# A change to a kernel

A Trainium2 kernel in raw Bass. Each change is traced through the code before it is run; then its result is given, and at the end why.

## The inputs

From the reference program:

~~~python
D_MODEL = 1024
BATCH = 1
SEQ = 512
DEPTH = 1
GRID_W = 64
CTX_LEN = 256
D_HYENA = 512
HYENA_ORDER = 2
FILTER_EMB = 33
FILTER_WIDTH = 64
FILTER_TARGET = 1e-2
FAST_DECAY_PCT = 0.3
SLOW_DECAY_PCT = 1.5
N_HEADS = 4
HEAD_DIM = 64
D_ATTN = N_HEADS * 2 * HEAD_DIM
ROPE_BASE = 10000.0
Q_BLOCK = 128
D_FF = ((8 * D_MODEL + 3 * 256 - 1) // (3 * 256)) * 256
EPS = 1e-6
OFF_Q = (HYENA_ORDER + 1) * D_HYENA
OFF_K = OFF_Q + D_ATTN
OFF_V = OFF_K + D_ATTN
OFF_G = OFF_V + D_ATTN
N_COLS = OFF_G + 2 * D_MODEL
DEPTH_2 = 2
N_MIXERS = 2
CHUNK = 128
GMLP_WIDTH = 2 * D_MODEL
GMLP_GROUPS = 8
GMLP_GROUP_DIM = GMLP_WIDTH // GMLP_GROUPS
FOX_HEAD_DIM = 64
FOX_HEADS = D_MODEL // FOX_HEAD_DIM
FOX_WIDTH = FOX_HEADS * FOX_HEAD_DIM
D_FF_2 = 4 * D_MODEL
N_GMLP = (DEPTH_2 + 1) // 2
N_FOX = DEPTH_2 // 2
RMS_EPS = 1e-6
LN_EPS = 1e-5
_drawn_inputs = setup_inputs
def setup_inputs(seed=0):
    out = dict(first_inputs(seed))
    for name, value in second_inputs(seed + 1).items():
        if name != "x":
            out[name + "_2"] = value
    return out
def setup_inputs(seed=0):
    import zlib
    import numpy as np
    out = dict(_drawn_inputs(seed))
    spreads = {}
    factors = {'g_mix_post': 2.955,
     'g_ffn_post': 3.081,
     'hy_conv_b': 8.0,
     'hy_f_b1': 3.416,
     'hy_f_b2': 2.826,
     'hy_f_freq': 8.0,
     'lambda_q1': 8.0,
     'lambda_k1': 8.0,
     'lambda_q2': 3.493,
     'att_subln_g': 4.174,
     'gmlp_ln_g_2': 7.426,
     'gmlp_ln_b_2': 7.322,
     'fox_q_g_2': 8.0,
     'fox_k_g_2': 8.0,
     'mix_norm_g_2': 3.221}
    for name, (base, spread) in spreads.items():
        noise = np.random.default_rng([zlib.crc32(name.encode()), seed]).standard_normal(out[name].shape)
        drawn = base * np.exp(spread * noise) if base else spread * noise
        out[name] = __import__('jax').numpy.asarray(drawn.astype(out[name].dtype))
    for name, factor in factors.items():
        out[name] = (out[name] * factor).astype(out[name].dtype)
    return out
~~~

## The kernel

This version passes the check below. Parts that the changes do not touch are left out, as marked.

~~~python
import math
from contextlib import ExitStack
import concourse.bass as bass
from concourse import mybir
F32 = mybir.dt.float32
F32R = mybir.dt.float32r
ALU = mybir.AluOpType
ACT = mybir.ActivationFunctionType
AX = mybir.AxisListType
P = 128
D = 1024
KD = D // P
L = 512
NT = L // P
CTX = 256
NKEY = L + CTX
KT = NKEY // P
HEADS = 4
HY = 512
HC = HY // P
FF = 2816
FC = FF // P
EPS = 1e-6
LN_EPS = 1e-5
LAM_INIT = 0.2
MAGIC = 12582912.0
RING = 4
ADA_T = 48
PHASES = [("hyena", 12, 12), ("qkv", 12, 12), ("mix", 24, 32), ("wout", 8, 8), ("gateup", 44, 44),
# ... lines 30 to 33 left out
TB, CB = {}, {}
_t, _c = 0, RING
for _n, _nt, _nc in PHASES:
    TB[_n], CB[_n] = _t, _c
    _t += _nt
    _c += _nc
TILES = _t
COLS, NCOLS = {}, 0
# ... lines 42 to 47 left out
NORMS = ["mix_pre", "ctx", "mix_post", "ffn_pre", "ffn_post", "g_mix", "mlp0", "fox", "mlp1"]
def build(nc, a):
    ctx = ExitStack()
    with ctx:
        def sb(name, shape, dt=F32):
            return ctx.enter_context(nc.sbuf_tensor(name, shape, dt))
        def sem(name):
            return ctx.enter_context(nc.semaphore(name))
        def overlay(start, specs):
            with ExitStack() as s:
                if start:
                    s.enter_context(nc.sbuf_tensor(f"gap_{specs[0][0]}", [P, start // 4], F32))
                return [s.enter_context(nc.sbuf_tensor(n, sh, dt)) for n, sh, dt in specs]
        KB = 1024
# ... lines 62 to 71 left out
        blk64 = sb("blk64", [P, P])
        ident = sb("ident", [P, P])
        rot = sb("rot", [P, P])
        cmask = sb("cmask", [P, P])
        acol = sb("acol", [P, 64])
        small = sb("small", [P, 96])
        zcol = sb("zcol", [P, 1])
        epsc = sb("epsc", [P, 2])
        sq = [sb(f"sq{i}", [P, L]) for i in range(2)]
        tmp = [sb(f"tmp{i}", [P, L]) for i in range(2)]
        std = sb("std", [P, L])
        rstd = sb("rstd", [P, L])
        HB = 0
        BIG = 32 * KB
        hh, hl = overlay(HB, [("h_hi", [P, KD, L], F32R), ("h_lo", [P, KD, L], F32R)])
# ... lines 87 to 120 left out
        (foh, fol, wf, lf, cpos, cneg, fsq, frs, qa, ka, fvT, fvn, fsg, fp, fpT) = overlay(BIG, [
            ("fo_hi", [P, KD, L], F32R), ("fo_lo", [P, KD, L], F32R), ("wf", [P, KD, 16], F32),
            ("lf", [16, 4, L], F32), ("cpos", [16, L], F32), ("cneg", [16, L], F32),
            ("fsq", [P, 2, L], F32), ("frs", [P, L], F32),
            ("qa", [66, 2, L], F32), ("ka", [66, 2, L], F32), ("fvT", [P, L], F32), ("fvn", [P, NT, P], F32),
            ("fsg", [P, L], F32), ("fp", [P, 2, L], F32), ("fpT", [P, NT, L], F32)])
        with ExitStack() as s:
            bank = [s.enter_context(nc.psum_tensor(f"bank{i}", [P, L], F32)) for i in range(8)]
        acc, aux = bank[0:4], bank[4:8]
        with ExitStack() as s:
            sc0, sc1, trT = (s.enter_context(nc.psum_tensor(n, [P, 2 * L], F32)) for n in ("scores0", "scores1", "weightsT"))
        scores = [sc0, sc1]
        w_landed = [sem(f"w_landed{i}") for i in range(RING)]
        w_hi, w_lo, w_used, ada_used, c_free = (sem(n) for n in ("w_hi", "w_lo", "w_used", "ada_used", "c_free"))
        d_cols, d_filt, d_dft, d_att, d_x, d_ws, d_wf, d_c, d_crow, d_out, d_filt2 = (sem(n) for n in (
            "d_cols", "d_filt", "d_dft", "d_att", "d_x", "d_ws", "d_wf", "d_c", "d_crow", "d_out", "d_filt2"))
# ... lines 137 to 147 left out
        x_rd = sem("x_rd")
# ... lines 149 to 162 left out
        x_sq, x_ss, x_std, x_rs, x_qk, x_vt, x_vtr, x_vn, x_sg, x_s, x_mk, x_mx, x_p, x_rc, x_pn, x_pt, x_pe, x_o, x_og, x_hi, x_lo = (
            sem(n) for n in ("x_sq", "x_ss", "x_std", "x_rs", "x_qk", "x_vt", "x_vtr", "x_vn", "x_sg", "x_s", "x_mk",
                             "x_mx", "x_p", "x_rc", "x_pn", "x_pt", "x_pe", "x_o", "x_og", "x_hi", "x_lo"))
        def col(name, k=0, n=1, rows=P):
            return cols[0:rows, COLS[name] + k:COLS[name] + k + n]
        ACOL = {"mix_pre": 0, "ctx": 8, "mix_post": 16, "ffn_pre": 24, "ffn_post": 32}
        def adac(part, k, which=0):
            m = (part * KD + k) * 2 + which
            return ada[:, m:m + 1]
# ... lines 172 to 184 left out
        PRE = [n for n in NORMS if n not in ("mix_post", "ffn_post")]
        POST = ["mix_post", "ffn_post"]
        TAIL = "dn1b"
        block = ctx.enter_context(nc.Block())
        @block.sync
        def _(sp):
            sp.dma_start(cols[:], a["cols"]).then_inc(d_cols, 16)
            sp.dma_start(zT[:], a["zT"]).then_inc(d_filt, 16)
            sp.dma_start(fw1[:], a["fw1"]).then_inc(d_filt, 16)
            sp.dma_start(fw2[:], a["fw2"]).then_inc(d_filt, 16)
            sp.dma_start(fw3[:], a["fw3"]).then_inc(d_filt2, 16)
            sp.dma_start(dec[:], a["decay"]).then_inc(d_filt2, 16)
            sp.dma_start(hb[:], a["hbias"]).then_inc(d_filt2, 16)
            sp.dma_start(C0[:], a["dft"][0]).then_inc(d_filt2, 16)
            sp.dma_start(S0[:], a["dft"][1]).then_inc(d_filt2, 16)
            for s in range(RING):
                sp.dma_start(raw[s][:], a["w"][s:s + 1].rearrange("o p k n -> p (o k) n")).then_inc(w_landed[s], 16)
            with sp.Fori(1, ADA_T // RING) as i:
                for s in range(RING):
                    sp.wait_ge(ada_used, i * RING + (s - RING + 1))
                    sp.dma_start(raw[s][:], a["w"][bass.ds(i * RING + s, 1)].rearrange("o p k n -> p (o k) n")).then_inc(w_landed[s], 16)
            for s in range(RING):
                sp.wait_ge(ada_used, ADA_T - RING + s + 1)
                sp.dma_start(raw[s][:], a["w"][ADA_T + s:ADA_T + s + 1].rearrange("o p k n -> p (o k) n")).then_inc(w_landed[s], 16)
            with sp.Fori(1, TILES // RING) as i:
                for s in range(RING):
                    sp.wait_ge(w_lo, i * RING + (s - RING + 1))
                    sp.dma_start(raw[s][:], a["w"][bass.ds(i * RING + (s + ADA_T), 1)].rearrange("o p k n -> p (o k) n")).then_inc(w_landed[s], 16)
        @block.gpsimd
        def _(g):
# ... lines 215 to 236 left out
        def _(act):
            A = nc.scalar.activation
# ... lines 239 to 242 left out
            def one(ap):
                return ap.rearrange("p (o n) -> p o n", o=1)
            def hi_split(v, s, first=False):
                act.wait_ge(w_landed[s], v * 4 + (16 * (ADA_T // RING) + 16 - 4 * s))
                if not first:
                    act.wait_ge(w_used, v - (RING - 1))
                A(whi[s][:], raw[s][:], ACT.Copy).then_inc(w_hi, 1)
            def norm_act(name):
                n = NORMS.index(name)
                act.wait_ge(nm_sum, n * KD + KD)
                W = norm_of(name)[5]
                A(std[:, 0:W], aux[3][:, 0:W], ACT.Sqrt, bias=epsc[:, 0:1]).then_inc(nm_std, 1)
            def norm_apply_act(name):
                n = PRE.index(name)
                _, _, sh, hi_, _, W = norm_of(name)
                for k in range(KD):
                    act.wait_ge(nm_tmp, n * KD + k + 1)
                    A(hi_[:, k, :], tmp[k % 2][:, 0:W], ACT.Identity, bias=sh(k)).then_inc(h_hi, 1)
# ... lines 261 to 303 left out
            def v_natural(h):
                act.wait_ge(v_tr, h + 1)
                A(vN[:, h, 0:4, :], aux[2][:].rearrange("p (t n) -> p t n", t=4), ACT.Copy)
                A(vN[:, h, 4:6, :], aux[3][:, 0:CTX].rearrange("p (t n) -> p t n", t=2), ACT.Copy).then_inc(v_nat, 1)
# ... lines 308 to 411 left out
            def mlp_up(i, base, nbase):
                for s in range(RING):
                    v = i * RING + (base + s)
                    hi_split(v + 2, (s + 2) % RING)
                    act.wait_ge(w_used, v + 1)
                    A(sq[s % 2][:], acc[s][:], ACT.Relu).then_inc(c_free, 1)
                    act.wait_ge(m_rsq, i * RING + (nbase + s + 1))
                    A(mh[:, bass.ds(i * 4 + s, 1), :], tmp[s % 2][:].rearrange("p (o n) -> p o n", o=1), ACT.Copy).then_inc(m_rhi, 1)
            def mlp(layer, last):
                for half in range(2):
                    n = layer * 2 + half
                    with act.Fori(0, 4) as i:
                        mlp_up(i, TB[f"up{layer}{'ab'[half]}"], n * 16)
                    b = TB[f"dn{layer}{'ab'[half]}"]
                    for v in range(b, b + 16):
                        if v + 2 < TILES:
                            hi_split(v + 2, (v + 2) % RING)
# ... lines 429 to 432 left out
            norm_apply_act("fox")
            act.dma_start(wf[:], a["wf"]).then_inc(d_wf, 16)
            act.wait_ge(x_fl, 1)
            A(lf[:, 0, :], aux[0][0:16, :], ACT.Identity, bias=col("b_f", rows=16)).then_inc(x_lf, 1)
            act.wait_ge(x_lf, 1)
            A(lf[:, 1, :], lf[:, 0, :], ACT.Abs).then_inc(x_lf, 1)
            act.wait_ge(x_lf, 2)
            A(lf[:, 2, :], lf[:, 1, :], ACT.Exp, scale=-1.0).then_inc(x_lf, 1)
            act.wait_ge(x_lf, 3)
            A(lf[:, 1, :], lf[:, 2, :], ACT.Ln, bias=ones[0:16, 0:1]).then_inc(x_lf, 1)
            act.wait_ge(x_c, 2)
            act.dma_start(a["scratch"][0], cpos[:]).then_inc(d_c, 16)
            act.dma_start(a["scratch"][1], cneg[:]).then_inc(d_c, 16)
            act.wait_ge(d_c, 32)
            act.wait_ge(x_ini, 2)
            with act.Fori(0, 8) as i:
                for e in range(2):
                    act.dma_start(qa[65:66, e, :], a["scratch"][0, bass.ds(i * 2 + e, 1), :]).then_inc(d_crow, 16)
                    act.dma_start(ka[64:65, e, :], a["scratch"][1, bass.ds(i * 2 + e, 1), :]).then_inc(d_crow, 16)
                for s in range(RING):
                    v = i * RING + (TB["fox"] + s)
                    hi_split(v + 2, (s + 2) % RING)
                    act.wait_ge(w_used, v + 1)
                    if s < 2:
                        A(fsq[:, s, :], acc[s][:], ACT.Square).then_inc(x_sq, 1)
                        act.wait_ge(x_ss, i * 2 + (s + 1))
                        act.wait_ge(x_rs, i * 2 + s) if s else None
                        A(std[:], aux[3][:], ACT.Sqrt, bias=epsc[:, 0:1]).then_inc(x_std, 1)
                    elif s == 2:
                        A(fvT[:], acc[2][:], ACT.Copy).then_inc(x_vt, 1)
                        act.wait_ge(x_vtr, i + 1)
                        A(fvn[:], aux[3][:].rearrange("p (t n) -> p t n", t=NT), ACT.Copy).then_inc(x_vn, 1)
                    else:
                        A(fsg[:], acc[3][:], ACT.Sigmoid).then_inc(x_sg, 1)
                for e in range(2):
                    for qi in range(NT):
                        n = e * 4 + qi
                        W = (qi + 1) * P
                        act.wait_ge(x_mx, i * 8 + (n + 1))
                        A(fp[:, qi % 2, 0:W], aux[qi % 2][:, 0:W], ACT.Exp, bias=small[:, 40 + n:41 + n],
                          accum_out=small[:, 48 + n:49 + n]).then_inc(x_p, 1)
                        act.wait_ge(x_pt, i * 8 + (n + 1))
                        if qi == 0 and e == 1:
                            act.wait_ge(x_o, i * 2 + 1)
                        A(fpT[:, 0:qi + 1, qi * P:(qi + 1) * P], aux[2][:, 0:W].rearrange("p (t n) -> p t n", n=P), ACT.Copy).then_inc(x_pe, 1)
                act.wait_ge(x_og, i + 2)
                A(foh[:, bass.ds(i, 1), :], tmp[0][:].rearrange("p (o n) -> p o n", o=1), ACT.Copy).then_inc(x_hi, 1)
# ... lines 480 to 484 left out
            for k in range(KD):
                act.wait_ge(c_free, CB["dn1b"] + k + 1)
                act.dma_start(a["out"][:, k, :], xT[:, k, :]).then_inc(d_out, 16)
            act.wait_ge(d_out, 16 * KD)
        @block.tensor
        def _(pe):
            mm = nc.tensor.matmul
            def tile(v, s, bank_, xh, xl, blocks=8, start=True, stop=True, last=True, first_block=0, free=None):
                pe.wait_ge(w_lo, v + 1)
                if free is not None:
                    pe.wait_ge(c_free, free)
                for k in range(blocks):
                    b = first_block + k
                    m1 = mm(bank_, whi[s][:, b, :], xh[k], start=start and k == 0, stop=False)
                    mm(bank_, whi[s][:, b, :], xl[k], start=False, stop=False)
                    m1 = mm(bank_, wlo[s][:, b, :], xh[k], start=False, stop=stop and k == blocks - 1)
                if last:
                    m1.then_inc(w_used, 1)
            def chunks(t, n0, n1):
                return [t[:, k, :] for k in range(n0, n1)]
            def norm_pe(name):
                n = NORMS.index(name)
                W = norm_of(name)[5]
                for k in range(KD):
                    pe.wait_ge(nm_sq, n * KD + k + 1)
                    mm(aux[3][:, 0:W], ones_d[:], sq[k % 2][:, 0:W], start=k == 0, stop=k == KD - 1).then_inc(nm_sum, 1)
            H = (chunks(hh, 0, KD), chunks(hl, 0, KD))
            pe.wait_ge(d_filt, 48)
# ... lines 513 to 585 left out
            def rotate(u):
                pe.wait_ge(c_free, CB["qkv"] + u + 1)
                if u:
                    pe.wait_ge(q_done, u)
                mm(aux[2][:], rot[:], qe[:, u % 2, 0:L], start=True, stop=True).then_inc(q_rot, 1)
            def v_transposes(h):
                pe.wait_ge(c_free, CB["qkv"] + h + 9)
                pe.wait_ge(kv_ev, h + 5)
                if h == 0:
                    pe.wait_ge(q_done, 8)
                else:
                    pe.wait_ge(v_nat, h)
                for t in range(KT):
                    b = aux[2] if t < 4 else aux[3]
                    m1 = nc.tensor.transpose(b[:, (t % 4) * P:(t % 4 + 1) * P], qe[:, h % 2, t * P:(t + 1) * P], ident[:])
                m1.then_inc(v_tr, 1)
# ... lines 602 to 623 left out
                def score(qi):
                    for m in range(2):
                        n = (h * NT + qi) * 2 + m
                        if n >= 2:
                            pe.wait_ge(a_p, n - 1)
                        r = slice(64 * m, 64 * m + 64)
                        mm(scores[m][:, 0:L], qT[r, h, qi * P:(qi + 1) * P], kT[r, h, 0:L], start=True, stop=True)
                        mm(scores[m][:, L:NKEY], qT[r, h, qi * P:(qi + 1) * P], kT[r, h, L:NKEY], start=True, stop=True).then_inc(a_s, 1)
                def weights_t(qi):
                    n = h * NT + qi
                    pe.wait_ge(a_cm, n + 1)
                    if n:
                        pe.wait_ge(a_ev, n)
                    for t in range(KT):
                        m1 = nc.tensor.transpose(trT[:, t * P:(t + 1) * P], pp[:, qi % 2, 0, t * P:(t + 1) * P], ident[:])
                    m1.then_inc(a_tr, 1)
# ... lines 640 to 688 left out
            def g_in(first):
                with pe.Fori(0, 4) as i:
                    for s in range(4):
                        tile(i * 4 + (TB["g_in"] + first + s), s, acc[s][:], *H, free=i * 4 + (CB["g_in"] + first + s - 3))
# ... lines 693 to 704 left out
            def spatial(c):
                pe.wait_ge(gvn, c + 1)
                if c >= 4:
                    pe.wait_ge(gta, c - 3)
                for t in range(NT):
                    m1 = mm(acc[c % 4][:, t * P:(t + 1) * P], vn[:, c % 2, t * P:(t + 1) * P], wsT[:, c // 2, :], start=True, stop=True)
                m1.then_inc(gsp, 1)
# ... lines 712 to 723 left out
            def wide(name, xh, xl):
                with pe.Fori(0, 2) as i:
                    for cc in range(4):
                        for part in range(2):
                            tile(i * 8 + (TB[name] + 2 * cc + part), (2 * cc + part) % 4, acc[cc][:], chunks(xh, 8 * part, 8 * part + 8),
                                 chunks(xl, 8 * part, 8 * part + 8), start=part == 0, stop=part == 1,
                                 free=i * 4 + (CB[name] + cc - 3) if part == 0 else None)
            wide("g_out", ghi, glo)
            def mlp(layer):
                for half in range(2):
                    up, dn = f"up{layer}{'ab'[half]}", f"dn{layer}{'ab'[half]}"
                    pe.wait_ge(c_free, CB[up])
                    with pe.Fori(0, 4) as i:
                        for s in range(4):
                            tile(i * 4 + (TB[up] + s), s, acc[s][:], *H, free=i * 4 + (CB[up] + s - 3))
                    pe.wait_ge(c_free, CB[dn])
                    pe.wait_ge(m_rlo, 16 * (layer * 2 + half + 1))
                    wide(dn, mh, ml)
            norm_pe("mlp0")
# ... lines 743 to 745 left out
            pe.wait_ge(h_lo, 6 * KD)
            pe.wait_ge(d_wf, 16)
            for part in (hh, hl):
                for k in range(KD):
                    m1 = mm(aux[0][0:16, :], wf[:, k, :], part[:, k, :].bitcast(F32), start=part is hh and k == 0, stop=part is hl and k == KD - 1)
            m1.then_inc(x_fl, 1)
            pe.wait_ge(c_free, CB["fox"])
            pe.wait_ge(x_lf, 1)
            with pe.Fori(0, 8) as i:
                def project(s):
                    tile(i * 4 + (TB["fox"] + s), s, acc[s][:], *H, free=i * 4 + (CB["fox"] + s - 3))
                project(0)
                for s in range(2):
                    project(s + 1)
                    pe.wait_ge(x_sq, i * 2 + (s + 1))
                    if s == 0:
                        pe.wait_ge(x_og, i + 1)
                    else:
                        pe.wait_ge(x_std, i * 2 + 1)
                    mm(aux[3][:], blk64[:], fsq[:, s, :], start=True, stop=True).then_inc(x_ss, 1)
                project(3)
                pe.wait_ge(x_vt, i + 1)
                pe.wait_ge(x_std, i * 2 + 2)
                for t in range(NT):
                    m1 = nc.tensor.transpose(aux[3][:, t * P:(t + 1) * P], fvT[:, t * P:(t + 1) * P], ident[:])
                m1.then_inc(x_vtr, 1)
                pe.wait_ge(x_qk, i * 2 + 2)
                pe.wait_ge(d_crow, i * 64 + 64)
                def score(n):
                    e, qi = n // 4, n % 4
                    pe.wait_ge(x_p, i * 8 + (n + 7 if False else n - 1)) if n >= 2 else None
                    mm(aux[qi % 2][:, 0:(qi + 1) * P], qa[:, e, qi * P:(qi + 1) * P], ka[:, e, 0:(qi + 1) * P],
                       start=True, stop=True).then_inc(x_s, 1)
                def weights_t(n):
                    e, qi = n // 4, n % 4
                    pe.wait_ge(x_pn, i * 8 + (n + 1))
                    if n:
                        pe.wait_ge(x_pe, i * 8 + n)
                    for t in range(qi + 1):
                        m1 = nc.tensor.transpose(aux[2][:, t * P:(t + 1) * P], fp[:, qi % 2, t * P:(t + 1) * P], ident[:])
                    m1.then_inc(x_pt, 1)
                def out(e):
                    pe.wait_ge(x_pe, i * 8 + (4 * e + 4))
                    if e == 0:
                        pe.wait_ge(x_vn, i + 1)
                    r = slice(64 * e, 64 * e + 64)
                    for t in range(NT):
                        m1 = mm(aux[3][r, t * P:L], fvn[:, t, r], fpT[:, t, t * P:L], start=t == 0, stop=t == NT - 1)
                    m1.then_inc(x_o, 1)
                for n in range(8):
                    score(n)
                    if n:
                        weights_t(n - 1)
                    if n == 4:
                        out(0)
                weights_t(7)
                out(1)
            pe.wait_ge(c_free, CB["fox_out"])
            pe.wait_ge(x_lo, KD)
            with pe.Fori(0, 2) as i:
                for s in range(4):
# ... lines 807 to 811 left out
        def _(v):
            V = nc.vector
            TT = V.tensor_tensor
            STT = V.scalar_tensor_tensor
            step = [0]
            def then(ins):
                step[0] += 1
                ins.then_inc(v_step, 1)
                v.wait_ge(v_step, step[0])
            def one(ap):
                return ap.rearrange("p (o n) -> p o n", o=1)
            def norm_dve(name):
                n = NORMS.index(name)
                src, W = norm_of(name)[0], norm_of(name)[5]
                for k in range(KD):
                    if k >= 2:
                        v.wait_ge(nm_sum, n * KD + k - 1)
                    TT(sq[k % 2][:, 0:W], src[:, k, 0:W], src[:, k, 0:W], ALU.mult).then_inc(nm_sq, 1)
                v.wait_ge(nm_std, n + 1)
                then(V.reciprocal(rstd[:, 0:W], std[:, 0:W]))
            def norm_apply(name):
                n = PRE.index(name)
                src, g, sh, hi_, lo_, W = norm_of(name)
                def lo_of(k):
                    v.wait_ge(h_hi, n * KD + k + 1)
                    STT(out=lo_[:, k, :], in0=tmp[k % 2][:, 0:W], scalar=sh(k), in1=hi_[:, k, :].bitcast(F32), op0=ALU.add,
                        op1=ALU.subtract).then_inc(h_lo, 1)
                for k in range(KD):
                    if k >= 2:
                        lo_of(k - 2)
                        v.wait_ge(h_lo, n * KD + k - 1)
                    STT(out=tmp[k % 2][:, 0:W], in0=src[:, k, :], scalar=g(k), in1=rstd[:, 0:W], op0=ALU.mult, op1=ALU.mult).then_inc(nm_tmp, 1)
                lo_of(KD - 2)
                lo_of(KD - 1)
                v.wait_ge(h_lo, n * KD + KD)
            def residual(name):
                src, g = norm_of(name)[0:2]
                for k in range(KD):
                    then(STT(out=tmp[k % 2][:], in0=src[:, k, :], scalar=g(k), in1=rstd[:], op0=ALU.mult, op1=ALU.mult))
                    m1 = TT(xT[:, k, :], xT[:, k, :], tmp[k % 2][:], ALU.add)
                    if k == KD - 1:
                        then(m1)
# ... lines 854 to 911 left out
            def z_lo(c):
                v.wait_ge(hy_zhi, c + 1)
                TT(zlo[:, c, :], tmp[c % 2][:], zhi[:, c, :].bitcast(F32), ALU.subtract).then_inc(hy_zlo, 1)
# ... lines 915 to 983 left out
            def evacuate(name, dst, n_tiles, add=False):
                with v.Fori(0, 2) as i:
                    for s in range(4):
                        v.wait_ge(w_used, i * (4 * n_tiles) + (TB[name] + n_tiles * (s + 1)))
                        d = dst[:, bass.ds(i * 4 + s, 1), :]
                        if add:
                            TT(d, one(acc[s][:]), d, ALU.add).then_inc(c_free, 1)
                        else:
                            V.tensor_copy(d, one(acc[s][:])).then_inc(c_free, 1)
                v.wait_ge(c_free, CB[name] + 8)
# ... lines 994 to 1019 left out
            def g_lo(c):
                v.wait_ge(ghis, c + 1)
                TT(glo[:, c, :], gt[:, c % 2, 1, :], ghi[:, c, :].bitcast(F32), ALU.subtract).then_inc(glos, 1)
            for c in range(16):
# ... lines 1024 to 1026 left out
                TT(gt[:, c % 2, 0, :].rearrange("p (t n) -> p t n", n=P), acc[c % 4][:].rearrange("p (t n) -> p t n", n=P),
                   bsb[:, c // 2:c // 2 + 1, :].to_broadcast([P, NT, P]), ALU.add).then_inc(gta, 1)
                v.wait_ge(gta, c + 1)
                TT(gt[:, c % 2, 1, :], gt[:, c % 2, 0, :], guT[:, c, :], ALU.mult).then_inc(gtm, 1)
# ... lines 1031 to 1035 left out
            def mlp(layer):
                for half in range(2):
                    n = 16 * (layer * 2 + half)
                    with v.Fori(0, 4) as i:
                        for s in range(4):
                            v.wait_ge(c_free, i * 4 + (CB[f"up{layer}{'ab'[half]}"] + s + 1))
                            TT(tmp[s % 2][:], sq[s % 2][:], sq[s % 2][:], ALU.mult).then_inc(m_rsq, 1)
                            v.wait_ge(m_rhi, i * 4 + (n + s + 1))
                            TT(ml[:, bass.ds(i * 4 + s, 1), :], one(tmp[s % 2][:]), mh[:, bass.ds(i * 4 + s, 1), :].bitcast(F32),
                               ALU.subtract).then_inc(m_rlo, 1)
                    evacuate(f"dn{layer}{'ab'[half]}", xT, 2, add=True)
            mlp(0)
            V.memset(qa[64:66, :, :], 1.0).then_inc(x_ini, 1)
            V.memset(ka[64:66, :, :], 1.0).then_inc(x_ini, 1)
            norm_dve("fox")
            norm_apply("fox")
            v.wait_ge(x_lf, 4)
            then(V.memset(lf[:, 2, :], 1.0))
            then(STT(out=lf[:, 3, :], in0=lf[:, 0, :], scalar=0.0, in1=lf[:, 1, :], op0=ALU.min, op1=ALU.subtract))
            V.tensor_tensor_scan(cpos[:], lf[:, 2, :], lf[:, 3, :], 0.0, ALU.mult, ALU.add).then_inc(x_c, 1)
            v.wait_ge(x_c, 1)
            V.tensor_scalar(cneg[:], cpos[:], -1.0, None, ALU.mult).then_inc(x_c, 1)
            v.wait_ge(x_c, 2)
            V.memset(tmp[1][:, 0:1], 0.0).then_inc(x_og, 1)
            with v.Fori(0, 8) as i:
                for s in range(2):
                    v.wait_ge(x_std, i * 2 + (s + 1))
                    if s:
                        v.wait_ge(x_qk, i * 2 + 1)
                    V.reciprocal(frs[:], std[:]).then_inc(x_rs, 1)
                    v.wait_ge(x_rs, i * 2 + (s + 1))
                    if s:
                        v.wait_ge(x_sg, i + 1)
                    dst = (qa, ka)[s]
                    for e in range(2):
                        r = slice(64 * e, 64 * e + 64)
                        g_ = small[r, 7:8] if s == 0 else cols[r, COLS["k_g"]:COLS["k_g"] + 1]
                        m1 = STT(out=dst[0:64, e, :], in0=acc[s][r, :], scalar=g_, in1=frs[r, :], op0=ALU.mult, op1=ALU.mult)
                    m1.then_inc(x_qk, 1)
                v.wait_ge(x_qk, i * 2 + 2)
                V.memset(tmp[1][:, 0:1], 0.0).then_inc(c_free, 4)
                for n in range(8):
                    e, qi = n // 4, n % 4
                    W = (qi + 1) * P
                    b = aux[qi % 2]
                    v.wait_ge(x_s, i * 8 + (n + 1))
                    TT(b[:, qi * P:W], b[:, qi * P:W], cmask[:], ALU.add).then_inc(x_mk, 1)
                    v.wait_ge(x_mk, i * 8 + (n + 1))
                    V.reduce_max(small[:, 56 + n:57 + n], b[:, 0:W], AX.X).then_inc(x_rc, 1)
                    v.wait_ge(x_rc, i * 8 + (n + 1))
                    V.tensor_scalar(small[:, 40 + n:41 + n], small[:, 56 + n:57 + n], -1.0, None, ALU.mult).then_inc(x_mx, 1)
                    v.wait_ge(x_p, i * 8 + (n + 1))
                    V.reciprocal(small[:, 64 + n:65 + n], small[:, 48 + n:49 + n]).then_inc(x_rd, 1)
                    v.wait_ge(x_rd, i * 8 + (n + 1))
                    V.tensor_scalar(fp[:, qi % 2, 0:W], fp[:, qi % 2, 0:W], small[:, 64 + n:65 + n], None, ALU.mult).then_inc(x_pn, 1)
                v.wait_ge(x_o, i * 2 + 2)
                TT(tmp[0][:], aux[3][:], fsg[:], ALU.mult).then_inc(x_og, 1)
                v.wait_ge(x_hi, i + 1)
                TT(fol[:, bass.ds(i, 1), :], one(tmp[0][:]), foh[:, bass.ds(i, 1), :].bitcast(F32), ALU.subtract).then_inc(x_lo, 1)
# ... lines 1095 to 1124 left out
    cmask = np.where(d[:, None] >= d[None, :], 0.0, -1e30)
    out = {"dft": dft, "zT": z, "decay": dec, "rope": rope, "rot": rot, "cmask": cmask, "ident": np.eye(P)}
    return {n: np.ascontiguousarray(x.astype(np.float32)) for n, x in out.items()}
def _blocks(np, w):
    k, m = w.shape
    return w.reshape(k // P, P, m // P, P).transpose(2, 1, 0, 3)
# ... lines 1131 to 1136 left out
    fox = _blocks(np, x["fox_w_in_2"][0][:, :4096])
# ... lines 1138 to 1158 left out
    def wide(name, m):
        b = ADA_T + TB[name]
        w[b:b + 16:2] = m[:, :, :8]
        w[b + 1:b + 16:2] = m[:, :, 8:]
# ... lines 1163 to 1165 left out
        for half in range(2):
# ... lines 1167 to 1175 left out
    def put(name, v, off=0, rows=P):
        v = np.asarray(v).reshape(-1, rows).T
        cols[:rows, COLS[name] + off:COLS[name] + off + v.shape[1]] = v
# ... lines 1179 to 1201 left out
    def chunked(m):
        return np.ascontiguousarray(m.T.reshape(-1, P, m.shape[0]).transpose(1, 0, 2))
# ... lines 1204 to 1211 left out
def kernel(**inputs):
# ... lines 1213 to 1219 left out
    for n, v in arrays.items():
        given[f"in_{n}"] = np.ascontiguousarray(v)
        args[n] = nc.dram_tensor(f"in_{n}", v.shape, F32, kind="ExternalInput").ap()
    args["scratch"] = nc.dram_tensor("scratch", (2, 16, L), F32, kind="Internal").ap()
    args["out"] = nc.dram_tensor("out", (P, KD, L), F32, kind="ExternalOutput").ap()
# ... lines 1225 to 1228 left out
~~~

## The check

Each version is built for the chip and then run in the instruction-level simulator with its race detector on. The run must end, and the outputs must be finite and agree with the reference within bounds. A version can fail by a data race, a semaphore race, a deadlock, NaN or inf, wrong values, a read of memory that it has not written, or a refusal by the build. The simulator fills memory that was never written with NaN and refuses most reads of bytes that still belong to an earlier tile.

## Change 1, to the kernel above

~~~diff
--- before.py
+++ after.py
@@ -118,12 +118,12 @@
             ("vn", [P, 2, L], F32), ("gt", [P, 2, 2, L], F32), ("lmean", [P, L], F32), ("lrs", [P, L], F32)])
         (glo,) = overlay(BIG, [("gate_lo", [P, 16, L], F32R)])
         mh, ml, = overlay(BIG, [("mlp_hi", [P, 16, L], F32R), ("mlp_lo", [P, 16, L], F32R)])
-        (foh, fol, wf, lf, cpos, cneg, fsq, frs, qa, ka, fvT, fvn, fsg, fp, fpT) = overlay(BIG, [
+        foh, fol, wf, fsq, frs, qa, ka, fvT, fvn, fsg, fp, fog, fpT = overlay(BIG, [
             ("fo_hi", [P, KD, L], F32R), ("fo_lo", [P, KD, L], F32R), ("wf", [P, KD, 16], F32),
-            ("lf", [16, 4, L], F32), ("cpos", [16, L], F32), ("cneg", [16, L], F32),
             ("fsq", [P, 2, L], F32), ("frs", [P, L], F32),
-            ("qa", [66, 2, L], F32), ("ka", [66, 2, L], F32), ("fvT", [P, L], F32), ("fvn", [P, NT, P], F32),
-            ("fsg", [P, L], F32), ("fp", [P, 2, L], F32), ("fpT", [P, NT, L], F32)])
+            ("qa", [66, 2, 2, L], F32), ("ka", [66, 2, 2, L], F32), ("fvT", [P, L], F32), ("fvn", [P, 2, NT, P], F32),
+            ("fsg", [P, 2, L], F32), ("fp", [P, 2, L], F32), ("fog", [P, L], F32), ("fpT", [P, 2, NT, L], F32)])
+        lf, cpos, cneg = overlay(BIG + 76 * KB, [("lf", [16, 4, L], F32), ("cpos", [16, L], F32), ("cneg", [16, L], F32)])
         with ExitStack() as s:
             bank = [s.enter_context(nc.psum_tensor(f"bank{i}", [P, L], F32)) for i in range(8)]
         acc, aux = bank[0:4], bank[4:8]
@@ -132,8 +132,8 @@
         scores = [sc0, sc1]
         w_landed = [sem(f"w_landed{i}") for i in range(RING)]
         w_hi, w_lo, w_used, ada_used, c_free = (sem(n) for n in ("w_hi", "w_lo", "w_used", "ada_used", "c_free"))
-        d_cols, d_filt, d_dft, d_att, d_x, d_ws, d_wf, d_c, d_crow, d_out, d_filt2 = (sem(n) for n in (
-            "d_cols", "d_filt", "d_dft", "d_att", "d_x", "d_ws", "d_wf", "d_c", "d_crow", "d_out", "d_filt2"))
+        d_cols, d_filt, d_dft, d_att, d_x, d_ws, d_wf, d_c, d_out, d_filt2 = (sem(n) for n in (
+            "d_cols", "d_filt", "d_dft", "d_att", "d_x", "d_ws", "d_wf", "d_c", "d_out", "d_filt2"))
         consts, c_silu, ada_ready, lam_prod, lam_mm, lam_exp, lam_ready = (sem(n) for n in (
             "consts", "c_silu", "ada_ready", "lam_prod", "lam_mm", "lam_exp", "lam_ready"))
         f_mm, f_arg, f_sin, f_ab, f_eo, g_mm, g_used, f_dve, f_dec = (sem(n) for n in (
@@ -145,7 +145,8 @@
         hy_u, hy_pw, hy_y, hy_inv, hy_yd, hy_z, hy_zhi, hy_zlo = (sem(n) for n in (
             "hy_u", "hy_pw", "hy_y", "hy_inv", "hy_yd", "hy_z", "hy_zhi", "hy_zlo"))
         v_step = sem("v_step")
-        x_rd = sem("x_rd")
+        x_sg = sem("x_sg")
+        d_crow = [sem(f"d_crow{i}") for i in range(2)]
         kv_ev, q_rot, q_done, v_tr, v_nat = (sem(n) for n in (
             "kv_ev", "q_rot", "q_done", "v_tr", "v_nat"))
         a_s, a_mx, a_p, a_cm, a_tr, a_ev, a_o, a_sq, a_ss, a_std, a_tmp, a_hi, a_lo, a_ch = (sem(n) for n in (
@@ -160,9 +161,9 @@
         m_r, m_rsq, m_rhi, m_rlo, m_dn = (sem(n) for n in ("m_relu", "m_rsq", "m_rhi", "m_rlo", "m_dn"))
         x_fl, x_lf, x_c, x_ini = (sem(n) for n in ("x_fl", "x_lf", "x_c", "x_ini"))
         x_lfv = sem("x_lfv")
-        x_sq, x_ss, x_std, x_rs, x_qk, x_vt, x_vtr, x_vn, x_sg, x_s, x_mk, x_mx, x_p, x_rc, x_pn, x_pt, x_pe, x_o, x_og, x_hi, x_lo = (
-            sem(n) for n in ("x_sq", "x_ss", "x_std", "x_rs", "x_qk", "x_vt", "x_vtr", "x_vn", "x_sg", "x_s", "x_mk",
-                             "x_mx", "x_p", "x_rc", "x_pn", "x_pt", "x_pe", "x_o", "x_og", "x_hi", "x_lo"))
+        x_sq, x_ss, x_std, x_rs, x_qk, x_vt, x_vtr, x_vn, x_gt, x_s, x_mk, x_mx, x_p, x_rc, x_rd, x_pn, x_pt, x_pe, x_o, x_og, x_hi, x_lo = (
+            sem(n) for n in ("x_sq", "x_ss", "x_std", "x_rs", "x_qk", "x_vt", "x_vtr", "x_vn", "x_gt", "x_s", "x_mk",
+                             "x_mx", "x_p", "x_rc", "x_rd", "x_pn", "x_pt", "x_pe", "x_o", "x_og", "x_hi", "x_lo"))
         def col(name, k=0, n=1, rows=P):
             return cols[0:rows, COLS[name] + k:COLS[name] + k + n]
         ACOL = {"mix_pre": 0, "ctx": 8, "mix_post": 16, "ffn_pre": 24, "ffn_post": 32}
@@ -182,6 +183,13 @@
                 return ff_out, (lambda k: acol[:, 32 + k:33 + k]), None, None, None, L
             g, o = {"g_mix": ("mixn", 0), "mlp0": ("mlpn", 0), "fox": ("mixn", 8), "mlp1": ("mlpn", 8)}[name]
             return xT, (lambda k: col(g, o + k)), (lambda k: zcol[:, 0:1]), hh, hl, L
+        def fox_steps(engine, step):
+            step(0, None, 0)
+            step(1, 0, 1)
+            with engine.Fori(0, 3) as j:
+                step(j * 2 + 2, j * 2 + 1, 0)
+                step(j * 2 + 3, j * 2 + 2, 1)
+            step(None, 7, 0)
         PRE = [n for n in NORMS if n not in ("mix_post", "ffn_post")]
         POST = ["mix_post", "ffn_post"]
         TAIL = "dn1b"
@@ -445,38 +453,56 @@
             act.dma_start(a["scratch"][1], cneg[:]).then_inc(d_c, 16)
             act.wait_ge(d_c, 32)
             act.wait_ge(x_ini, 2)
-            with act.Fori(0, 8) as i:
-                for e in range(2):
-                    act.dma_start(qa[65:66, e, :], a["scratch"][0, bass.ds(i * 2 + e, 1), :]).then_inc(d_crow, 16)
-                    act.dma_start(ka[64:65, e, :], a["scratch"][1, bass.ds(i * 2 + e, 1), :]).then_inc(d_crow, 16)
-                for s in range(RING):
-                    v = i * RING + (TB["fox"] + s)
-                    hi_split(v + 2, (s + 2) % RING)
-                    act.wait_ge(w_used, v + 1)
-                    if s < 2:
-                        A(fsq[:, s, :], acc[s][:], ACT.Square).then_inc(x_sq, 1)
-                        act.wait_ge(x_ss, i * 2 + (s + 1))
-                        act.wait_ge(x_rs, i * 2 + s) if s else None
-                        A(std[:], aux[3][:], ACT.Sqrt, bias=epsc[:, 0:1]).then_inc(x_std, 1)
-                    elif s == 2:
-                        A(fvT[:], acc[2][:], ACT.Copy).then_inc(x_vt, 1)
-                        act.wait_ge(x_vtr, i + 1)
-                        A(fvn[:], aux[3][:].rearrange("p (t n) -> p t n", t=NT), ACT.Copy).then_inc(x_vn, 1)
-                    else:
-                        A(fsg[:], acc[3][:], ACT.Sigmoid).then_inc(x_sg, 1)
-                for e in range(2):
-                    for qi in range(NT):
-                        n = e * 4 + qi
+            def fox_act(g, a_, par):
+                if g is not None:
+                    v0 = g * RING + TB["fox"]
+                    for e in range(2):
+                        act.dma_start(qa[65:66, par, e, :], a["scratch"][0, one_of(g * 2 + e), :]).then_inc(d_crow[par], 16)
+                        act.dma_start(ka[64:65, par, e, :], a["scratch"][1, one_of(g * 2 + e), :]).then_inc(d_crow[par], 16)
+                def weights_out(n):
+                    e, qi = n // 4, n % 4
+                    act.wait_ge(x_pt, a_ * 8 + (n + 1))
+                    A(fpT[:, e, 0:qi + 1, qi * P:(qi + 1) * P], aux[2][:, 0:(qi + 1) * P].rearrange("p (t n) -> p t n", n=P), ACT.Copy).then_inc(x_pe, 1)
+                for n in range(8):
+                    if g is not None and n % 2 == 0:
+                        hi_split(v0 + (n // 2 + 2), (n // 2 + 2) % RING)
+                    if a_ is not None and n:
+                        weights_out(n - 1)
+                    if a_ is not None:
+                        e, qi = n // 4, n % 4
                         W = (qi + 1) * P
-                        act.wait_ge(x_mx, i * 8 + (n + 1))
+                        act.wait_ge(x_mx, a_ * 8 + (n + 1))
                         A(fp[:, qi % 2, 0:W], aux[qi % 2][:, 0:W], ACT.Exp, bias=small[:, 40 + n:41 + n],
                           accum_out=small[:, 48 + n:49 + n]).then_inc(x_p, 1)
-                        act.wait_ge(x_pt, i * 8 + (n + 1))
-                        if qi == 0 and e == 1:
-                            act.wait_ge(x_o, i * 2 + 1)
-                        A(fpT[:, 0:qi + 1, qi * P:(qi + 1) * P], aux[2][:, 0:W].rearrange("p (t n) -> p t n", n=P), ACT.Copy).then_inc(x_pe, 1)
-                act.wait_ge(x_og, i + 2)
-                A(foh[:, bass.ds(i, 1), :], tmp[0][:].rearrange("p (o n) -> p o n", o=1), ACT.Copy).then_inc(x_hi, 1)
+                    if n == 0 and a_ is not None and not (isinstance(a_, int) and a_ == 0):
+                        act.wait_ge(x_og, a_ * 2)
+                        A(foh[:, one_of(a_ - 1), :], one(fog[:]), ACT.Copy).then_inc(x_hi, 1)
+                    if g is None:
+                        continue
+                    if n in (2, 4):
+                        s = n // 2 - 1
+                        act.wait_ge(w_used, v0 + (s + 1))
+                        A(fsq[:, s, :], acc[s][:], ACT.Square).then_inc(x_sq, 1)
+                    if n == 5:
+                        for s in range(2):
+                            act.wait_ge(x_ss, g * 2 + (s + 1))
+                            A((std, rstd)[s][:], (aux[3], acc[3])[s][:], ACT.Sqrt, bias=epsc[:, 0:1]).then_inc(x_std, 1)
+                    if n == 6:
+                        act.wait_ge(w_used, v0 + 3)
+                        A(fvT[:], acc[2][:], ACT.Copy).then_inc(x_vt, 1)
+                    if n == 7:
+                        act.wait_ge(x_vtr, g + 1)
+                        A(fvn[:, par, :, :], aux[3][:].rearrange("p (t n) -> p t n", t=NT), ACT.Copy).then_inc(x_vn, 1)
+                if a_ is not None:
+                    weights_out(7)
+                if g is not None:
+                    act.wait_ge(w_used, v0 + 4)
+                    A(fsg[:, par, :], acc[3][:], ACT.Exp, scale=-1.0).then_inc(x_gt, 1)
+            def one_of(index):
+                return bass.ds(index, 1)
+            fox_steps(act, fox_act)
+            act.wait_ge(x_og, 16)
+            A(foh[:, 7, :], fog[:], ACT.Copy).then_inc(x_hi, 1)
             for v in range(TB["fox_out"], TB["fox_out"] + 8):
                 hi_split(v + 2, (v + 2) % RING)
             norm_act("mlp1")
@@ -751,55 +777,72 @@
             m1.then_inc(x_fl, 1)
             pe.wait_ge(c_free, CB["fox"])
             pe.wait_ge(x_lf, 1)
-            with pe.Fori(0, 8) as i:
-                def project(s):
-                    tile(i * 4 + (TB["fox"] + s), s, acc[s][:], *H, free=i * 4 + (CB["fox"] + s - 3))
-                project(0)
-                for s in range(2):
-                    project(s + 1)
-                    pe.wait_ge(x_sq, i * 2 + (s + 1))
-                    if s == 0:
-                        pe.wait_ge(x_og, i + 1)
-                    else:
-                        pe.wait_ge(x_std, i * 2 + 1)
-                    mm(aux[3][:], blk64[:], fsq[:, s, :], start=True, stop=True).then_inc(x_ss, 1)
-                project(3)
-                pe.wait_ge(x_vt, i + 1)
-                pe.wait_ge(x_std, i * 2 + 2)
-                for t in range(NT):
-                    m1 = nc.tensor.transpose(aux[3][:, t * P:(t + 1) * P], fvT[:, t * P:(t + 1) * P], ident[:])
-                m1.then_inc(x_vtr, 1)
-                pe.wait_ge(x_qk, i * 2 + 2)
-                pe.wait_ge(d_crow, i * 64 + 64)
+            def fox_pe(g, a_, par):
+                ap_ = 1 - par
+                def half(n):
+                    s, part = n // 2, n % 2
+                    if part == 0 and not (isinstance(g, int) and g == 0):
+                        freed, count = ((x_qk, g * 2 - 1), (x_qk, g * 2), (x_vt, g), (x_gt, g))[s]
+                        pe.wait_ge(freed, count)
+                    if n == 6:
+                        pe.wait_ge(x_std, g * 2 + 2)
+                    tile(g * RING + (TB["fox"] + s), s, acc[s][:], chunks(hh, 4 * part, 4 * part + 4), chunks(hl, 4 * part, 4 * part + 4),
+                         blocks=4, first_block=4 * part, start=part == 0, stop=part == 1, last=part == 1)
                 def score(n):
                     e, qi = n // 4, n % 4
-                    pe.wait_ge(x_p, i * 8 + (n + 7 if False else n - 1)) if n >= 2 else None
-                    mm(aux[qi % 2][:, 0:(qi + 1) * P], qa[:, e, qi * P:(qi + 1) * P], ka[:, e, 0:(qi + 1) * P],
+                    if n == 0:
+                        pe.wait_ge(x_qk, a_ * 2 + 2)
+                        pe.wait_ge(d_crow[ap_], a_ * 32 + (64 if ap_ == 0 else 32))
+                    if n >= 2:
+                        pe.wait_ge(x_p, a_ * 8 + (n - 1))
+                    mm(aux[qi % 2][:, 0:(qi + 1) * P], qa[:, ap_, e, qi * P:(qi + 1) * P], ka[:, ap_, e, 0:(qi + 1) * P],
                        start=True, stop=True).then_inc(x_s, 1)
                 def weights_t(n):
                     e, qi = n // 4, n % 4
-                    pe.wait_ge(x_pn, i * 8 + (n + 1))
+                    pe.wait_ge(x_pn, a_ * 8 + (n + 1))
                     if n:
-                        pe.wait_ge(x_pe, i * 8 + n)
+                        pe.wait_ge(x_pe, a_ * 8 + n)
                     for t in range(qi + 1):
                         m1 = nc.tensor.transpose(aux[2][:, t * P:(t + 1) * P], fp[:, qi % 2, t * P:(t + 1) * P], ident[:])
                     m1.then_inc(x_pt, 1)
                 def out(e):
-                    pe.wait_ge(x_pe, i * 8 + (4 * e + 4))
-                    if e == 0:
-                        pe.wait_ge(x_vn, i + 1)
+                    pe.wait_ge(x_pe, a_ * 8 + (4 * e + 4))
+                    if g is not None:
+                        pe.wait_ge(x_std, g * 2 + 1) if e == 0 else pe.wait_ge(x_vn, g + 1)
                     r = slice(64 * e, 64 * e + 64)
                     for t in range(NT):
-                        m1 = mm(aux[3][r, t * P:L], fvn[:, t, r], fpT[:, t, t * P:L], start=t == 0, stop=t == NT - 1)
+                        m1 = mm(aux[3][r, t * P:L], fvn[:, ap_, t, r], fpT[:, e, t, t * P:L], start=t == 0, stop=t == NT - 1)
                     m1.then_inc(x_o, 1)
                 for n in range(8):
-                    score(n)
-                    if n:
+                    if a_ is not None:
+                        score(n)
+                    if g is not None:
+                        half(n)
+                    if a_ is not None and n:
                         weights_t(n - 1)
-                    if n == 4:
+                    if n == 4 and g is not None:
+                        if a_ is not None and not (isinstance(a_, int) and a_ == 0):
+                            pe.wait_ge(x_og, a_ * 2)
+                        if not (isinstance(g, int) and g == 0):
+                            pe.wait_ge(x_gt, g)
+                        for s in range(2):
+                            pe.wait_ge(x_sq, g * 2 + (s + 1))
+                            mm((aux[3], acc[3])[s][:], blk64[:], fsq[:, s, :], start=True, stop=True).then_inc(x_ss, 1)
+                    if n == 5 and a_ is not None:
                         out(0)
-                weights_t(7)
-                out(1)
+                    if n == 6 and g is not None:
+                        pe.wait_ge(x_vt, g + 1)
+                        if a_ is not None:
+                            pe.wait_ge(x_og, a_ * 2 + 1)
+                        else:
+                            pe.wait_ge(x_std, g * 2 + 2)
+                        for t in range(NT):
+                            m1 = nc.tensor.transpose(aux[3][:, t * P:(t + 1) * P], fvT[:, t * P:(t + 1) * P], ident[:])
+                        m1.then_inc(x_vtr, 1)
+                if a_ is not None:
+                    weights_t(7)
+                    out(1)
+            fox_steps(pe, fox_pe)
             pe.wait_ge(c_free, CB["fox_out"])
             pe.wait_ge(x_lo, KD)
             with pe.Fori(0, 2) as i:
@@ -1056,42 +1099,58 @@
             v.wait_ge(x_c, 1)
             V.tensor_scalar(cneg[:], cpos[:], -1.0, None, ALU.mult).then_inc(x_c, 1)
             v.wait_ge(x_c, 2)
-            V.memset(tmp[1][:, 0:1], 0.0).then_inc(x_og, 1)
-            with v.Fori(0, 8) as i:
-                for s in range(2):
-                    v.wait_ge(x_std, i * 2 + (s + 1))
-                    if s:
-                        v.wait_ge(x_qk, i * 2 + 1)
-                    V.reciprocal(frs[:], std[:]).then_inc(x_rs, 1)
-                    v.wait_ge(x_rs, i * 2 + (s + 1))
-                    if s:
-                        v.wait_ge(x_sg, i + 1)
-                    dst = (qa, ka)[s]
+            def fox_dve(g, a_, par):
+                ap_ = 1 - par
+                def head_out(e):
+                    v.wait_ge(x_o, a_ * 2 + (e + 1))
+                    r = slice(64 * e, 64 * e + 64)
+                    TT(fog[r, :], aux[3][r, :], fsg[r, ap_, :], ALU.mult).then_inc(x_og, 1)
+                def normalize(s):
+                    rs = (std, rstd)[s]
+                    v.wait_ge(x_std, g * 2 + (s + 1))
+                    V.reciprocal(frs[:], rs[:]).then_inc(x_rs, 1)
+                    v.wait_ge(x_rs, g * 2 + (s + 1))
                     for e in range(2):
                         r = slice(64 * e, 64 * e + 64)
                         g_ = small[r, 7:8] if s == 0 else cols[r, COLS["k_g"]:COLS["k_g"] + 1]
-                        m1 = STT(out=dst[0:64, e, :], in0=acc[s][r, :], scalar=g_, in1=frs[r, :], op0=ALU.mult, op1=ALU.mult)
+                        m1 = STT(out=(qa, ka)[s][0:64, par, e, :], in0=acc[s][r, :], scalar=g_, in1=frs[r, :], op0=ALU.mult, op1=ALU.mult)
                     m1.then_inc(x_qk, 1)
-                v.wait_ge(x_qk, i * 2 + 2)
-                V.memset(tmp[1][:, 0:1], 0.0).then_inc(c_free, 4)
+                    v.wait_ge(x_qk, g * 2 + (s + 1))
                 for n in range(8):
-                    e, qi = n // 4, n % 4
-                    W = (qi + 1) * P
-                    b = aux[qi % 2]
-                    v.wait_ge(x_s, i * 8 + (n + 1))
-                    TT(b[:, qi * P:W], b[:, qi * P:W], cmask[:], ALU.add).then_inc(x_mk, 1)
-                    v.wait_ge(x_mk, i * 8 + (n + 1))
-                    V.reduce_max(small[:, 56 + n:57 + n], b[:, 0:W], AX.X).then_inc(x_rc, 1)
-                    v.wait_ge(x_rc, i * 8 + (n + 1))
-                    V.tensor_scalar(small[:, 40 + n:41 + n], small[:, 56 + n:57 + n], -1.0, None, ALU.mult).then_inc(x_mx, 1)
-                    v.wait_ge(x_p, i * 8 + (n + 1))
-                    V.reciprocal(small[:, 64 + n:65 + n], small[:, 48 + n:49 + n]).then_inc(x_rd, 1)
-                    v.wait_ge(x_rd, i * 8 + (n + 1))
-                    V.tensor_scalar(fp[:, qi % 2, 0:W], fp[:, qi % 2, 0:W], small[:, 64 + n:65 + n], None, ALU.mult).then_inc(x_pn, 1)
-                v.wait_ge(x_o, i * 2 + 2)
-                TT(tmp[0][:], aux[3][:], fsg[:], ALU.mult).then_inc(x_og, 1)
-                v.wait_ge(x_hi, i + 1)
-                TT(fol[:, bass.ds(i, 1), :], one(tmp[0][:]), foh[:, bass.ds(i, 1), :].bitcast(F32), ALU.subtract).then_inc(x_lo, 1)
+                    if a_ is not None:
+                        e, qi = n // 4, n % 4
+                        W = (qi + 1) * P
+                        b = aux[qi % 2]
+                        v.wait_ge(x_s, a_ * 8 + (n + 1))
+                        TT(b[:, qi * P:W], b[:, qi * P:W], cmask[:], ALU.add).then_inc(x_mk, 1)
+                        v.wait_ge(x_mk, a_ * 8 + (n + 1))
+                        V.reduce_max(small[:, 56 + n:57 + n], b[:, 0:W], AX.X).then_inc(x_rc, 1)
+                        v.wait_ge(x_rc, a_ * 8 + (n + 1))
+                        V.tensor_scalar(small[:, 40 + n:41 + n], small[:, 56 + n:57 + n], -1.0, None, ALU.mult).then_inc(x_mx, 1)
+                        if n == 1 and not (isinstance(a_, int) and a_ == 0):
+                            v.wait_ge(x_hi, a_)
+                            TT(fol[:, bass.ds(a_ - 1, 1), :], one(fog[:]), foh[:, bass.ds(a_ - 1, 1), :].bitcast(F32), ALU.subtract).then_inc(x_lo, 1)
+                        if n == 2:
+                            v.wait_ge(x_gt, a_ + 1)
+                            V.tensor_scalar(fsg[:, ap_, :], fsg[:, ap_, :], 1.0, None, ALU.add).then_inc(x_sg, 1)
+                            v.wait_ge(x_sg, a_ + 1)
+                            V.reciprocal(fsg[:, ap_, :], fsg[:, ap_, :])
+                        if n == 7:
+                            head_out(0)
+                    if g is not None and n in (5, 6):
+                        normalize(n - 5)
+                    if a_ is not None:
+                        v.wait_ge(x_p, a_ * 8 + (n + 1))
+                        V.reciprocal(small[:, 64 + n:65 + n], small[:, 48 + n:49 + n]).then_inc(x_rd, 1)
+                        v.wait_ge(x_rd, a_ * 8 + (n + 1))
+                        V.tensor_scalar(fp[:, qi % 2, 0:W], fp[:, qi % 2, 0:W], small[:, 64 + n:65 + n], None, ALU.mult).then_inc(x_pn, 1)
+                if a_ is not None:
+                    head_out(1)
+            fox_steps(v, fox_dve)
+            v.wait_ge(x_hi, 8)
+            TT(fol[:, 7, :], fog[:], foh[:, 7, :].bitcast(F32), ALU.subtract).then_inc(x_lo, 1)
+            v.wait_ge(x_lo, 8)
+            V.memset(tmp[1][:, 0:1], 0.0).then_inc(c_free, 32)
             evacuate("fox_out", xT, 1, add=True)
             norm_dve("mlp1")
             norm_apply("mlp1")
~~~

### Trace

1. The hunks in order.
- Fox overlay: `qa`, `ka`, `fvn`, `fsg`, `fpT` gain a second copy, and `fog` is new. `lf`, `cpos`, `cneg` move to `BIG + 76 * KB`.
- Semaphores: `d_crow` becomes a list of two, `x_gt` is new, and `x_rd` and `x_sg` are declared in other places.
- `fox_steps`: calls step(0,None,0), step(1,0,1), a three-trip loop, and step(None,7,0).
- ScalarE: `fox_act` handles projections of head g and attention of head a_. It touches `std`, `rstd`, `fsg`, `fog`, `aux[3]`, `acc[3]`.
- TensorE: `fox_pe` splits each projection in halves between `score`, `weights_t` and `out`, and moves the sum-of-squares, the V transposes and the waits on `x_og`.
- VectorE: `fox_dve` has `head_out(e)`, two `x_og` increments per head, and the sigmoid finish. The `x_og` memset is gone, and one `c_free` increment of 32 replaces eight of 4.

2. Does the moved `lf` collide with `fpT`? From BIG in KiB: foh 0-16, fol 16-32, wf to 32.5, fsq to 36.5, frs to 38.5, qa to 46.5, ka to 54.5, fvT to 56.5, fvn to 60.5, fsg to 64.5, fp to 68.5, fog to 70.5, fpT to 86.5. `lf` is 76-84, `cpos` 84-86, `cneg` 86-88, so they overlap `fpT`. ScalarE writes `fpT` only after `act.wait_ge(x_c, 2)`, which follows the last VectorE read of `lf` and `cpos`, and after `act.wait_ge(d_c, 32)`, which ends both DMA reads. The overlap is ordered. `qa` and `ka` lie inside the old `mh`/`ml` range of 0-64. Their memsets follow `evacuate`, whose waits on `w_used` cover every read of those bytes. The total space includes omitted overlays, so no sum can be formed.

3. Are all rows of `qa` written? `V.memset(qa[64:66, :, :], 1.0)` covers both copies through the remaining dimensions. DMA then writes row 65 of `qa` and row 64 of `ka` after `x_ini` 2, and `normalize` writes rows 0-63. All 66 rows have a writer.

4. `d_crow` counts: head 0 puts 4 x 16 = 64 on `d_crow[0]`, and the wait is `0*32 + 64` = 64. Head 1 has 64 on `d_crow[1]`, wait 1*32+32 = 64. Head 2 has 128, wait 2*32+64 = 128. Head 7 has 256 and waits 7*32+32 = 256. Each is the full sum of everything issued on that semaphore, which is what the Trainium skill's DMA page asks for.

5. Step (0, None, 0). TensorE: halves 0-3 fill acc[0] and acc[1], and half 4 opens acc[2]. At n=4 it waits on `x_sq` 1 and 2, which ScalarE gives at its n=2 and n=4 after `w_used` v0+1 and v0+2. It then writes aux[3] and acc[3]. ScalarE's n=5 raises `x_std` to 2. Half 6 waits for `x_std` 2 before overwriting acc[3]. `x_vt` 1 needs `w_used` v0+3, given by half 5. Transposes, half 7, `x_vn` and `x_gt` follow. VectorE normalizes at n=5 and n=6, so `x_qk` = 2. This step ends. The weight ring keeps its order: ScalarE splits v0+2..v0+5 into slots 2, 3, 0, 1.

6. `rstd` now receives ScalarE output. Does VectorE still read it for the fox norm? `norm_apply_act` waited for all `nm_tmp` increments, each of which is attached to the instruction reading `rstd`. That closes the hazard. For later heads, `x_ss` follows half 0 and half 2, which wait on `x_qk` g*2-1 and g*2, so `std` and `rstd` were already consumed.

7. Accumulator reuse at g=1: acc[0] waits `x_qk` 1, acc[1] `x_qk` 2, acc[2] `x_vt` 1, acc[3] `x_gt` 1. Each is the last reader of that bank for head 0. The two sum-of-squares products wait `x_gt` g before acc[3]. These fit.

8. Step (1, 0, 1), n=0..4. `score(0)` needs `x_qk` 2 and `d_crow[0]` 64, both met. Each score from n=2 on waits on Exp n-2, each `weights_t(n-1)` on `x_pn` n. VectorE's n=0..3 supplies `x_pn` 1..4. At VectorE n=2 `x_gt` 1 is already there. At TensorE n=4: score(4) gives `x_s` 5, half(4), `weights_t(3)` gives `x_pt` 4, then `x_sq` 3 and 4 come from ScalarE's n=2 and n=4. The latter needs `x_mx` 5, which needs only `x_s` 5. `x_ss` becomes 4.

9. n=5. TensorE issues score(5), half(5), weights_t(4), then out(0). `out(0)` waits for `x_pe` 4 (ScalarE n=4) and `x_std` 3. ScalarE n=5 takes `x_pt` 5 and `x_mx` 6, then does both Sqrt, giving `x_std` 4. `x_o` becomes 1. VectorE normalizes head 1's query and gives `x_pn` 6.

10. n=6 on TensorE. score(6) waits `x_p` 5 and raises `x_s` to 7. half(6) waits `x_gt` 1 and `x_std` 4, both met. weights_t(5) gets `x_pn` 6 and `x_pe` 5. Then `pe.wait_ge(x_vt, g + 1)`, that is 2: ScalarE's n=6 copies acc[2] after `w_used` v0+3, so it is met. Next is `pe.wait_ge(x_og, a_ * 2 + 1)`, that is `x_og` >= 1. Who has incremented `x_og` by now?

11. The old memset on `x_og` is removed. Only `head_out` increments it. `head_out(0)` sits in VectorE under `if n == 7:`, after `v.wait_ge(x_s, a_ * 8 + (n + 1))`, that is `x_s` >= 8, and after the mask, maximum and negate of score 7. `head_out(1)` comes after the loop.

12. `x_s` 8 is raised only by score(7), the first instruction of TensorE's n=7 trip. That trip follows the n=6 block in program order, and the block stands at `x_og` >= 1 with `x_og` = 0. VectorE finishes n=6 and stands at `x_s` >= 8 with `x_s` = 7. ScalarE n=7 takes `weights_out(6)`, which waits `x_pt` 7 while only 6 is reached, so it stands too. Could anything else supply `x_og`? No other printed line increments it, and GpSimdE's omitted lines are unchanged. The cycle is closed: TensorE waits for VectorE's n=7, and VectorE waits for TensorE's n=7.

13. Remaining places, briefly. `c_free` gets 32 once, equal to eight times 4, and its first printed waiter afterwards is `CB["fox_out"]`. `x_lo` totals 8: a_=1..7 give seven, the tail one. The guards on `isinstance(a_, int)` skip only a_=0, since a_=7 is meant to pass with counts 14 and 7. The in-place `V.reciprocal(fsg...)` has no increment of its own. Its consumer `head_out(0)` follows several waits on later VectorE instructions, and is not reached.

14. Weighing: the cycle between `x_og` and `x_s` in the second fox step does not depend on timing, and nothing before it in the trace shows a fault. The forecast is a deadlock at head 0's attention, with `x_og` at 0 and `x_s` at 7.

Verdict before the run: it deadlocks (chance of passing: 3 in 100).

### Result

The version deadlocked.

~~~text
DeadlockException: Deadlock detected!
simulate(): machine quiescent with 54 timeline(s) still parked — deadlock:
  core 0 I-10182: parked on SemWait { wait: SyncWait { sync_type: semaphore, id: 227, ant_name: Some("x_s"), wait_mode: sem_ge_imm, wait_value: Some(8), wait_reg: None }, receive_overhead_ns: 7 }
  core 0 I-10980: parked on SemWait { wait: SyncWait { sync_type: semaphore, id: 105, ant_name: Some("w_lo"), wait_mode: sem_ge_reg, wait_value: None, wait_reg: Some("SP_tmp_145") }, receive_overhead_ns: 0 }
  core 0 I-1853: parked on SemWait { wait: SyncWait { sync_type: semaphore, id: 234, ant_name: Some("x_pt"), wait_mode: sem_ge_imm, wait_value: Some(7), wait_reg: None }, receive_overhead_ns: 8 }
[cut]
~~~

## Trying a fix

Steps 10 to 12 found this fault: the parked waits on `x_s` 8 and `x_pt` 7 are their VectorE and ScalarE ends; TensorE's `x_og` 1 lies likely in the cut part. `head_out(0)` must precede the wait on `x_s` 8, so VectorE's n=6 fits.

~~~diff
--- before.py
+++ after.py
@@ -1136,5 +1136,5 @@
                             v.wait_ge(x_sg, a_ + 1)
                             V.reciprocal(fsg[:, ap_, :], fsg[:, ap_, :])
-                        if n == 7:
+                        if n == 6:
                             head_out(0)
                     if g is not None and n in (5, 6):
~~~

`out(0)` is issued in TensorE's n=5, before score(6), so VectorE at n=6 finds `x_o` coming without needing anything past the block on `x_og`. The V transposes then pass and score(7) follows. Writing `fog` one trip earlier still follows its `fol` read at n=1 and the `fsg` reciprocal at n=2. The risk is a race or count in later steps that the deadlock hid; the recounted waits agree, so passing is likely. Chance of passing: 85 in 100.

The patched version passed the check.

The pass confirms that `x_og` 1 now comes before the wait on `x_s` 8, and that the later steps hold under the check; no chip ran it. It cures the fault and keeps the interleaving, though `normalize(1)` now waits behind `head_out(0)`. The try's "`head_out(0)` must precede the wait on `x_s` 8" is too strong: TensorE's `x_og` wait and V transposes could move behind `weights_t(6)` instead, untested.

## Why change 1 failed

The rule comes from the code: each engine runs its own stream in order, and a wait holds everything behind it. Before the change, TensorE's `x_og` wait counted the previous head's product (for the first head, only the memset ahead of the loop), and the V transposes came before any score of that trip, so that wait needed nothing TensorE issued later.

The cycle depends on no timing, so a chip would hang too (not run). The Trainium skill's debugging page names an unsatisfiable set of semaphore waits as a cause of hangs.

The trace in hindsight. Steps 10 to 12 decided it, and they hold. The failing run settles that the kernel gets no further than the second fox step. It leaves the later counts, such as 14 and 7 in step 13, unexercised; the patched version runs through them. Step 12 rested on left-out GpSimdE lines being unchanged, which the diff bears out. Step 2 left the space total open because of left-out lines; the build of the failing version settles that it fits.

To carry over. When a change interleaves two heads' work across engines trip by trip, check for each new or moved wait that its increment sits on the other engine before any wait that needs, directly or through a third engine, something the waiting engine issues only later.
